# A change to a kernel

A Trainium2 kernel in raw Bass. Each change is traced through the code before it is run; then its result is given, and at the end why.

## The inputs

From the reference program:

~~~python
D_MODEL = 1024
BATCH = 1
SEQ = 512
DEPTH = 1
CHUNK = 64
HEAD_DIM = 64
RWKV_HEADS = 8
D_RWKV = RWKV_HEADS * HEAD_DIM
DECAY_LORA = 64
ICLR_LORA = 64
DECAY_SCALE = 0.606531
GN_EPS = 64e-5
ATT_HEADS = 8
D_ATT = ATT_HEADS * HEAD_DIM
IDX_HEADS = 8
IDX_DIM = 64
TOPK_MAX = 256
Q_BLOCK = 128
NORM_EPS = 1e-6
N_RWKV_COLS = 3 * D_RWKV + DECAY_LORA + ICLR_LORA + D_RWKV
N_DSA_COLS = 3 * D_ATT + D_ATT + IDX_HEADS * IDX_DIM + IDX_DIM + IDX_HEADS
N_MERGE_COLS = 2 * D_MODEL
N_IN = N_RWKV_COLS + N_DSA_COLS + N_MERGE_COLS
RWKV_SPLITS = (D_RWKV, 2 * D_RWKV, 3 * D_RWKV, 3 * D_RWKV + DECAY_LORA,
               3 * D_RWKV + DECAY_LORA + ICLR_LORA)
DSA_SPLITS = (D_ATT, 2 * D_ATT, 3 * D_ATT, 4 * D_ATT,
              4 * D_ATT + IDX_HEADS * IDX_DIM,
              4 * D_ATT + IDX_HEADS * IDX_DIM + IDX_DIM)
_first_inputs = first_inputs
_narrow_inputs = first_inputs
GRID_W = 64
CTX_LEN = 256
D_MIX = D_MODEL
CONV_CH = D_MIX // 2
CONV_WIDTH = 31
def setup_inputs(seed=0):
    out = dict(first_inputs(seed))
    for name, value in second_inputs(seed + 1).items():
        if name != "x":
            out[name + "_2"] = value
    for name, value in third_inputs(seed + 2).items():
        if name != "x":
            out[name + "_3"] = value
    return out
def setup_inputs(seed=0):
    import zlib
    import numpy as np
    out = dict(_drawn_inputs(seed))
    spreads = {}
    factors = {'q_gain': 5.89,
     'k_gain': 7.6,
     'b_mod_2': 2.92,
     'norm_mix_g_2': 8.0,
     'conv_b_2': 7.84,
     'conv_ln_g_2': 8.0,
     'conv_ln_b_2': 8.0,
     'rpb_2': 8.0,
     'norm_ffn_g_2': 6.184}
    for name, (base, spread) in spreads.items():
        noise = np.random.default_rng([zlib.crc32(name.encode()), seed]).standard_normal(out[name].shape)
        drawn = base * np.exp(spread * noise) if base else spread * noise
        out[name] = jnp.asarray(drawn.astype(out[name].dtype))
    for name, factor in factors.items():
        out[name] = (out[name] * factor).astype(out[name].dtype)
    return out
~~~

## The kernel

This version passes the check below. Parts that the changes do not touch are left out, as marked.

~~~python
from contextlib import ExitStack, nullcontext
import numpy as np
import concourse.bass as bass
from concourse import mybir
F32 = mybir.dt.float32
ALU = mybir.AluOpType
ACT = mybir.ActivationFunctionType
AXX = mybir.AxisListType.X
MUL, ADD, SUB, MAX, MIN = ALU.mult, ALU.add, ALU.subtract, ALU.max, ALU.min
P = 128
T = 512
D = 1024
KD = D // P
TB = T // P
L = 256
HD = 64
BIG = 1e30
BANKS = 8
# ... lines 19 to 25 stand in the diff
E_ = 16
CAP = 64
FE = 2048
class Counter:
    def __init__(self, sem):
        self.sem, self.total, self.base = sem, 0, 0
# ... lines 32 to 34 left out
    def at(self, n):
        return self.base + n
# ... lines 37 to 39 left out
    def __call__(self, ins, sig=None, step=1):
        sig = sig or self.own
# ... lines 42 to 45 left out
    def after(self, sig, n):
        self.eng.wait_ge(sig.sem, sig.at(n))
# ... lines 48 to 63 left out
def mask_arrays():
# ... lines 65 to 76 left out
    half = {"L16": (row > col) & c16, "L": row > col, "U16": (row < col) & c16, "Uoff": (row < col) & ~c16,
            "I": row == col, "quarter": row % 32 == col}
    return np.concatenate([m[k].astype(np.float32) for k in MASKS] + [half[k].astype(np.float32) for k in HALF_MASKS], 1)
class Chip:
    def __init__(self, nc, ctx, arrays, plan):
        self.nc, self.ctx, self.A, self.plan = nc, ctx, arrays, plan
        def sb(name, shape, dt=F32):
            return ctx.enter_context(nc.sbuf_tensor(name, shape, dt))
        self.xT = sb("xT", [P, KD, T])
# ... lines 86 to 97 left out
        self.ps = ctx.enter_context(nc.psum_tensor("ps", [P, BANKS, 512], F32))
        self.S = {}
# ... lines 100 to 106 left out
        first = len(block1_plan(arrays) + block2_mixer_plan(arrays))
# ... lines 108 to 120 left out
    def counter(self, name):
        if name not in self.S:
            self.S[name] = Counter(self.ctx.enter_context(self.nc.semaphore(name)))
        return self.S[name].rebase()
    def counters(self, *names):
        return [self.counter(n) for n in names]
    def v(self, name, i=0, n=None):
        a, w = AT[name]
        return self.vec[:, a + i:a + i + (n or 1)]
# ... lines 130 to 137 left out
    def slot(self, i, n=1, kt=None):
        a = self.W[:, i:i + n, :].rearrange("p s n -> p (s n)")
        return a.rearrange("p (k t) -> p k t", t=T)
# ... lines 141 to 145 left out
    def stream(self, sp, upto):
        upto = min(upto, len(self.plan))
        while self.issued < upto:
# ... lines 149 to 152 left out
            sources, kt, c = self.plan[i]
            before = [j for j in range(i) if self.slot_of[j] == self.slot_of[i] and self.plan[j] is not None]
            if before:
                sp.wait_ge(*self.free_at[before[-1]])
            sig = self.loaded[self.slot_of[i]]
            dst = self.block_view(i)
            for src, c0, n in sources:
# ... lines 160 to 165 stand in the diff
            self.arrived[i] = (sig.sem, sig.total)
            self.issued += 1
# ... lines 168 to 170 left out
    def weight_parts(self, i):
        w = self.block_view(i)
# ... lines 173 to 180 left out
    def block_view(self, i):
        _, kt, c = self.plan[i]
        return self.slots[self.slot_of[i]][:, 0:kt * c].rearrange("p (k c) -> p k c", k=kt)
    def block_wait(self, eng, i):
        eng.wait_ge(*self.arrived[i])
def blocks(w, c0, c1):
    kt = w.shape[0] // P
# ... lines 188 to 193 left out
def joined(w, parts):
    c, sources = 0, []
    for c0, c1 in parts:
# ... lines 197 to 201 left out
def weight_sum(ch, i, n):
    def part(v, dve):
        (a11, a12, a21, a22), (s1, s2, s3, s4) = ch.weight_parts(i)
        if n == 0:
            ch.block_wait(dve, i)
        out, x, y, op = ((s1, a21, a22, ADD), (s2, s1, a11, SUB), (s3, a11, a21, SUB), (s4, a12, s2, SUB))[n]
        v(dve.tensor_tensor(out, x, y, op), ch.S["weight_sums"])
# ... lines 209 to 211 left out
def activation_sum(ch, n, source=None):
    def part(v, dve):
        (b11, b12, b21, b22), (t1, t2, t3, t4) = ch.activation_parts(source)
        out, x, y = ((t1, b12, b11), (t2, b22, t1), (t3, b22, b12), (t4, t2, b21))[n]
        v(dve.tensor_tensor(out, x, y, SUB), ch.S["h_sums"])
    return part
def activation_sums(ch, source=None):
    return seq(*[activation_sum(ch, n, source) for n in range(4)])
PRODUCTS = (1, 6, 7, 5, 3, 4, 2)
PLAIN_FIRST = (1, 2, 6, 7, 5, 3, 4)
def seven_tiles(ch, tiles, b, natural, dst, before=None, plain_first=False):
# ... lines 223 to 246 left out
def seven_into_stream(ch, tiles, b, n, source, room, gains=None):
# ... lines 248 to 254 left out
    def into(v, dve, out, x, gain, sig=None):
# ... lines 256 to 261 left out
        def part(v, dve, ps, sig):
            into(v, dve, out, taken(ps), gain, sig)
# ... lines 264 to 268 left out
        def part(v, dve, ps, sig):
            v(dve.tensor_tensor(u, u, taken(ps), op))
            into(v, dve, out, u, gain, sig)
# ... lines 272 to 278 left out
STREAM_DONE = [2, 3, 0, 1, 6, 7, 4, 5]
def norm_beside_seven(norm, beside, summed=True):
    vector_done = norm.ch.S["tile_vector_done"]
    def squares(done, *parts):
        def part(a, act):
            a.after(vector_done, done)
            for square in parts:
                square(a, act)
        return part
    beside.add(5, scalar=squares(6, norm.square(0), norm.square(1)), vector=None)
    beside.add(6, scalar=squares(7, norm.square(2), norm.square(3)), vector=norm.gather(1))
    beside.add(7, vector=seq(norm.gather(2), norm.gather(3)))
    beside.add(12, scalar=squares(13, norm.square(4), norm.square(5), norm.square_quarter(0)))
    beside.add(12, vector=seq(norm.gather(4), norm.gather(5)))
    beside.add(13, norm.sum_quarters if summed else None, squares(14, norm.square_quarter(1)))
def quarters(x, natural=False):
    if natural:
        return x[:, 0:2, 0:L], x[:, 2:4, 0:L], x[:, 0:2, L:2 * L], x[:, 2:4, L:2 * L]
    return x[:, 0:2, 0:L], x[:, 0:2, L:T], x[:, 2:4, 0:L], x[:, 2:4, L:T]
# ... lines 298 to 302 left out
def project(ch, nblocks, tiles, ahead=None, extra_sync=None, vector_first=None, vector_after=None, scalar_after=None,
            banks=BANKS, tensor_beside={}, vector_beside={}, scalar_beside={}, norm=None, normed_from=0, order=None, split=None,
            joined=None):
    nc = ch.nc
    first = ch.used
    R = banks
    order = order or list(range(R))
# ... lines 310 to 315 left out
    def shape(t):
        b, kind, where, src, ntok, _ = t
# ... lines 318 to 328 left out
    with nullcontext(joined) if joined else nc.Block() as block:
        @block.sync
        def _(sp):
            if extra_sync:
                extra_sync(sp)
            ch.stream(sp, first + nblocks + ahead)
        @block.tensor
        def _(pe):
# ... lines 337 to 341 left out
            if split:
                count, half_ready, between = split
                ch.block_wait(pe, first)
                half_ready(pe)
                for n in range(count):
                    _, _, where, src, ntok, _ = tiles[n]
# ... lines 348 to 351 left out
            for n, t in enumerate(tiles):
                b, kind, where, src, ntok, ev = t
                i = first + b if b is not None else None
                if b is not None and b != last:
                    ch.block_wait(pe, i)
# ... lines 357 to 451 left out
    ch.used = first + nblocks
# ... lines 453 to 463 left out
        dst, bias, first = bands[i]
        n = dst.shape[2]
        def part(v, dve, ps, sig):
            v(dve.tensor_tensor(dst, ps.rearrange("p (g r) -> p g r", r=32)[:, :, first:first + n],
                                bias.unsqueeze(2).to_broadcast([P, 4, n]), ADD), sig)
# ... lines 469 to 485 left out
    dst, bias, first = band
    n = dst.shape[2]
    def part(a, act, ps, sig):
        for g in range(4):
            a(act.activation(dst[:, g, :], ps[:, 32 * g + first:32 * g + first + n], ACT.Identity, bias=bias[:, g:g + 1]),
              sig if g == 3 else None)
# ... lines 492 to 497 left out
    a(act.activation(out, src, ACT.Ln, bias=eps, scale=scale))
    a(act.activation(out, out, ACT.Exp, scale=-0.5), done)
class Norm:
    def __init__(self, ch, src, dst, ntok, gain, shift, bank, sq, room, tag="", order=None):
        self.order = order or list(range(src.shape[1]))
        self.ch, self.src, self.dst, self.n, self.gain, self.bias = ch, src, dst, ntok, gain, shift
        self.kt, self.bank = src.shape[1], ch.ps[:, bank, 0:ntok]
        self.sq, self.rstd, self.tmp = sq[:, :, 0:ntok], room[:, 0, 0:ntok], room[:, 1:3, 0:ntok]
        self.squares, self.gathered, self.sums, self.rooted, self.scaled, self.shifted = ch.counters(
            *[tag + n for n in ("norm_squares", "norm_gathered", "norm_sums", "norm_root", "norm_scaled", "norm_shifted")])
# ... lines 508 to 510 left out
        def part(a, act):
            if k >= 4:
                a.after(self.gathered, k - 3)
            a(act.square(self.room(k), self.src[:, self.order[k], :]), self.squares)
        return part
    def gather(self, k):
        def part(v, dve):
            v.after(self.squares, k + 1)
            v(dve.tensor_tensor(self.room(0), self.room(0), self.room(k), ADD), self.gathered)
        return part
    def sum(self, pe):
        pe.wait_ge(self.gathered.sem, self.gathered.at(self.kt - 2))
        pe.matmul(self.bank, self.ch.m("ones"), self.room(0), start=True, stop=False)
        pe.wait_ge(self.squares.sem, self.squares.at(self.kt))
        pe.matmul(self.bank, self.ch.m("ones"), self.room(self.kt - 1), start=False, stop=True).then_inc(self.sums.sem, 1)
        self.sums.total += 1
    def square_quarter(self, i):
        n, cols = self.order[6], slice(i * L, (i + 1) * L)
        def part(a, act):
            a(act.square(self.tmp[:, i, :].rearrange("p (m t) -> p m t", m=2), self.src[:, n:n + 2, cols]), self.squares)
# ... lines 531 to 565 left out
class ChainedNorm:
    def __init__(self, ch, gain, gain2, sq, order):
        self.ch, self.order, self.kt, self.sq = ch, order, KD, sq
        self.src, self.dst, self.g, self.g2 = ch.xT, ch.hT, gain, gain2
        self.sum_bank, self.turn_bank, self.both_rooms, self.first_room = (ch.ps[:, i, :] for i in (0, 1, 6, 7))
        self.columns, self.both = ch.sm[:, 0:16].rearrange("p (k c) -> p k c", c=2), ch.sm[:, 16:24]
        self.r1, self.t, self.r2, self.half = (ch.sm[:, 168 + 4 * i:172 + 4 * i] for i in range(4))
        self.rows = sq[0:2, 0, :]
# ... lines 574 to 584 left out
        def part(a, act):
            if k >= 4:
                a.after(self.sums, k - 3)
            a(act.square(self.sq[:, k % 4, :], self.src[:, self.order[k], :]), self.squares)
        return part
    def sum(self, k):
        def part(pe):
# ... lines 592 to 594 left out
            pe.matmul(self.sum_bank[0:2, :], self.columns[:, self.order[k], :], self.sq[:, k % 4, :], start=k == 0,
                      stop=k == KD - 1).then_inc(self.sums.sem, 1)
# ... lines 597 to 633 left out
    def spread(self, pe):
        pe.wait_ge(self.inverted.sem, self.inverted.at(1))
        for room, r in ((self.both_rooms, self.r2), (self.first_room, self.r1)):
# ... lines 637 to 639 left out
            ins.then_inc(self.spread_out.sem, 1)
# ... lines 641 to 647 left out
    def scale_stream(self, k):
        def part(v, dve):
            v.after(self.spread_out, 2)
            v(dve.scalar_tensor_tensor(self.src[:, k, :], self.src[:, k, :], self.g[:, k:k + 1], self.first_room, MUL, MUL))
        return part
    def wait(self, eng, k):
        eng.wait_ge(self.scaled.sem, self.scaled.at(k + 1))
def seq(*parts):
    def run(*engine):
        for part in parts:
            part(*engine)
    return run
# ... lines 660 to 662 left out
    def add(self, where, tensor=None, scalar=None, vector=None):
        place = int(np.floor(where))
        for parts, key, part in ((self.tensor, where, tensor), (self.scalar, place, scalar),
                                 (self.vector, place, vector)):
            if part:
                parts[key] = seq(parts[key], part) if key in parts else part
    def project(self, ch, nblocks, tiles, **options):
        project(ch, nblocks, tiles, tensor_beside=self.tensor, scalar_beside=self.scalar,
                vector_beside=self.vector, **options)
def beside_stream(norm, n0=0):
    vector_done = norm.ch.S["tile_vector_done"]
    def square(k):
        def part(a, act):
            a.after(vector_done, n0 + k + 1)
            norm.square(k)(a, act)
        return part
    kt = norm.kt
# ... lines 680 to 686 left out
    nc, A, ps = ch.nc, ch.A, ch.ps
    got_vec, got_x, got_masks = ch.counters("vectors_loaded", "x_loaded", "masks_loaded")
    zeroed, conditions, squares, sums, rooted, rows, staged, turned, ready = ch.counters(
        "conditions_zeroed", "conditions_ready", "norm_squares", "norm_sums", "norm_root", "ada_rows", "rows_staged",
        "rows_turned", "h_ready")
    sq, rstd = ch.slot(4, 2), ch.slot(6)[:, 0, :]
    for b in range(4):
        ch.free_at[b] = (rows.sem, rows.at(b + 1))
# ... lines 695 to 762 left out
    ch.used = 6
# ... lines 764 to 770 left out
    tiles = []
    for b, (dst, first) in enumerate(outs):
# ... lines 773 to 780 left out
            tiles.append((b, "T", j * P, ch.hT, T, (part_a, part_v)))
    woven, n = modulated(ch, tiles, 5, bands2(ch, 0, 5))
    at = [next(i for i, w in enumerate(woven) if w[5] is t[5]) for t in tiles]
    beside = Beside()
    load = rwkv_prepare(ch, beside, at[1:5], at[5:9], at[13:17])
    beside.project(ch, n, woven, banks=4, ahead=1, extra_sync=load)
def rwkv_prepare(ch, beside, k_at, r_at, g_at):
    ps = ch.ps
# ... lines 789 to 791 left out
    before, cum, inverse = ch.slot(8), ch.slot(5), ch.slot(10)
    aux = ch.counter("aux_loaded")
    (sq_ready, th_ready, products, lora_out, roots, cum_ready, exps, cml_ready, bonus_in) = ch.counters(
        "key_square_ready", "tanh_ready", "prep_products", "lora_read", "roots_ready", "cum_ready",
        "exps_ready", "cml_ready", "bonus_in_ready")
    by_dve = ch.S["tile_vector_done"]
    def load(sp):
        for dst, src in ((wup[0:64, :], ch.A["w_up"]), (wup[64:128, :], ch.A["a_up"])):
# ... lines 800 to 894 left out
    nc, ps = ch.nc, ch.ps
    pairs = [(ch.slot(6), ch.slot(9)), (ch.slot(7), ch.slot(10)), (ch.slot(2), ch.slot(11)),
             (ch.slot(4), ch.rslot(7))]
    turned, copied = ch.counters("turned", "turned_copied")
# ... lines 899 to 911 left out
        def _(act):
            a = Line(act, ch.S["scalar_step"])
            for n in range(16):
                a.after(turned, n + 1)
                a(act.copy(pairs[n // 4][1][:, n % 4, :], ps[:, n % 4, :]), copied)
def rwkv_within_chunks(ch):
    nc, ps = ch.nc, ch.ps
# ... lines 919 to 921 left out
    order = [0, 2, 1, 3, 4, 6, 5, 7]
# ... lines 923 to 1028 left out
                v(dve.tensor_tensor(group(INV, g), group(XD, g), wide(ch.half_mask("I")), ADD), evacuated)
# ... lines 1030 to 1056 left out
    nc, ps = ch.nc, ch.ps
# ... lines 1058 to 1113 left out
    beside = Beside()
# ... lines 1115 to 1120 left out
    tiles = [(0, "N", s * P, ch.hT, T, copy_to(v_keys[:, s, :])) for s in range(4)]
    beside.project(ch, 1, tiles, banks=2, ahead=4)
def rwkv_output(ch):
    nc, ps = ch.nc, ch.ps
# ... lines 1125 to 1131 left out
    grams, masked, y_sum, y_out, sums, cen_out, sq_out, roots = ch.counters(
        "grams", "grams_masked", "y_sum", "y_out", "y_means", "y_centred", "y_squares", "y_roots")
# ... lines 1134 to 1172 left out
        def part(pe):
            pe.wait_ge(y_out.sem, y_out.at(j + 1))
            pe.wait_ge(masked.sem, masked.at(16))
            pe.matmul(ps[:, B0 + j, :], ch.m("blk64"), yT[:, j, :], start=True, stop=True).then_inc(sums.sem, 1)
            sums.total += 1
        return part
    def square_mean(j):
        def part(pe):
            pe.wait_ge(sq_out.sem, sq_out.at(j + 1))
            pe.matmul(ps[:, B0 + j, :], ch.m("blk64"), sq[j], start=True, stop=True).then_inc(sums.sem, 1)
            sums.total += 1
# ... lines 1184 to 1205 left out
        def part(a, act):
            a.after(y_sum, j + 1)
            a(act.copy(yT[:, j, :], ps[:, B0 + 4 + j % 2, :]), y_out)
# ... lines 1209 to 1220 left out
    beside = Beside()
# ... lines 1222 to 1229 left out
    tiles = [(3 * b, "T", j * P, ch.hT, T, copy_to(dst[:, j, :])) for b, dst in ((0, q), (1, k)) for j in range(4)]
    beside.project(ch, 4, tiles, banks=2, ahead=1)
def head_norm(ch, beside, places, tiles, mask, width, bank, sq, rt, eps_col=0):
    ps = ch.ps
    squares, sums, roots, normed = ch.counters("hn_squares", "hn_sums", "hn_roots", "hn_normed")
    def square(i):
        def part(a, act):
            if i >= 4:
                a.after(sums, i - 3)
            a(act.square(sq[:, i % 4, :], tiles[i][0]), squares)
# ... lines 1240 to 1257 left out
        def part(v, dve):
            x, gain = tiles[i]
            v.after(roots, i + 1)
            v(dve.reciprocal(rt[:, i % 4, :], rt[:, i % 4, :]))
            v(dve.scalar_tensor_tensor(x, x, gain, rt[:, i % 4, :], MUL, MUL), normed)
# ... lines 1263 to 1269 left out
    def __init__(self, ch, units, scale, bank, width, room, sinks=False):
        self.ch, self.units, self.scale, self.sinks = ch, units, scale, sinks
# ... lines 1272 to 1455 left out
        def part(pe):
            if i == 0:
                self.score(pe, 0)
            self.score(pe, i + 1)
            self.turn(pe, i - 2, 0)
            self.values(pe, i - 3)
            self.turn(pe, i - 2, 1)
# ... lines 1463 to 1624 left out
def block1(ch):
# ... lines 1626 to 1646 left out
            def part(v, dve, ps, sig, n=4 * b + j):
                v(dve.tensor_tensor(merged[:, n, :], ps, ga[:, n, :], MUL), sig)
# ... lines 1649 to 1653 left out
            def part(v, dve, ps, sig, n=4 * b + j):
                v(dve.tensor_tensor(tmp[:, n % 4, :], ps, gb[:, n, :], MUL), sig)
                v(dve.tensor_tensor(merged[:, n, :], merged[:, n, :], tmp[:, n % 4, :], ADD))
# ... lines 1657 to 1672 left out
    def load(sp):
        sp.dma_start(ctxT, ch.A["ctxT"].rearrange("(k p) t -> p k t", p=P)).then_inc(aux.sem, 16)
# ... lines 1675 to 1699 left out
    def part(v, dve):
        for o, j, c, g in ((24, 8, 0, "norm_mix_g_2"), (32, 8, 1, "norm_mix_g_2"), (40, 32, 0, "norm_ffn_g_2")):
            v(dve.scalar_tensor_tensor(ch.sm[:, o:o + 8], ch.mod2[:, j:j + 8, c], 1.0, ch.v(g, 0, 8), ADD, MUL))
# ... lines 1703 to 1753 left out
def neighbourhood_attention(ch, block, finish_convolution):
# ... lines 1755 to 1760 left out
    def load(sp):
        softened = att.softened
        for h in range(2, 8):
            if h >= 4:
                sp.wait_ge(softened.sem, softened.at(8 * (h // 2 - 1)))
            sp.dma_start(tab[h % 4], ch.A["rpb"][:, h * 896:(h + 1) * 896]).then_inc(loaded.sem, 16)
            loaded.total += 16
            sp.wait_ge(loaded.sem, loaded.total)
    pairs, both = [], (slice(0, 64), slice(64, 128))
    for j in range(4):
# ... lines 1771 to 1778 left out
        for s in range(4):
            c0 = (6 - 2 * s) * 64
# ... lines 1781 to 1788 left out
    multiplied, there = ch.counters("context_values", "context_values_there")
# ... lines 1790 to 1799 left out
        def part(a, act):
            a.after(multiplied, s + 1)
            a(act.copy(v[:, 4 + s, :], ch.ps[:, 7 - s, :]), there)
        return part
    def context_there(pe):
        pe.wait_ge(there.sem, there.at(2))
# ... lines 1806 to 1815 left out
def block2_mixer(ch, norm):
# ... lines 1817 to 1824 left out
    def load_tables(sp):
        norm.wait(sp, KD - 1)
        for h in range(2):
            sp.dma_start(ch.slot(10).rearrange("p a t -> p (a t)")[:, h * 896:(h + 1) * 896],
                         ch.A["rpb"][:, h * 896:(h + 1) * 896]).then_inc(loaded.sem, 16)
            loaded.total += 16
            sp.wait_ge(loaded.sem, loaded.total)
# ... lines 1832 to 1847 left out
    project(ch, 5, tiles, banks=7, vector_first=clear_ends, vector_after=seq(centre, scale), norm=norm,
            normed_from=4, ahead=2, extra_sync=load_tables, tensor_beside={20: total, 22: square_total},
            scalar_beside={20: square, 22: take_root}, vector_beside=vector_beside)
    neighbourhood_attention(ch, ch.used - 1, finish)
    both, tiles, out = ch.slot(7, 2), [], ch.used
# ... lines 1853 to 1857 left out
    def load(sp):
        sp.dma_start(wr, ch.A["w_router_2"].rearrange("(k p) e -> p k e", p=P)).then_inc(aux.sem, 16)
# ... lines 1860 to 1891 left out
def route(ch, norm, block, ntiles):
# ... lines 1893 to 1900 left out
    best = ch.sm[0:E_, 152:160]
    st = ch.sm[:, 96:100]
    rstd = ch.sm[:, 104:108]
    wide, rooted = (x.unsqueeze(2).to_broadcast([P, 4, E_]) for x in (st, rstd))
    ready, evicted = ch.S["tile_ready"], ch.S["tile_vector_done"]
# ... lines 1906 to 1913 stand in the diff
        sp.wait_ge(ready.sem, ready_all)
        ch.stream(sp, ch.used + len(ch.slots))
    @block.tensor
    def _(pe):
# ... lines 1918 to 1942 left out
        pe.wait_ge(roots.sem, roots.at(1))
        for s in range(4):
            ins = pe.transpose(ps[:, 0, 2 * s:2 * s + 2], root[:, s * P:(s + 1) * P], ch.m("ident")[0:2, 0:2])
        ins.then_inc(roots_turned.sem, 1)
# ... lines 1947 to 1955 left out
        for i in range(2):
# ... lines 1957 to 1961 left out
            ins.then_inc(spread.sem, 1)
# ... lines 1963 to 1978 left out
    def _(act):
# ... lines 1980 to 2004 left out
    def _(dve):
# ... lines 2006 to 2025 left out
        v(dve.tensor_scalar(sel, ps[:, 6, 0:64], 0.0, None, ALU.is_lt), marked)
        v.after(counted, 1)
# ... lines 2028 to 2033 stand in the diff
    aff, place = (ch.slot(2)[:, 3, 128 + 64 * i:192 + 64 * i].rearrange("p (s e) -> p s e", e=E_) for i in (0, 1))
    oh = ch.slot(3)[:, 0, 0:256].rearrange("p (s c) -> p s c", c=CAP)
    pw = ch.slot(3)[:, 1, :].rearrange("p (s c) -> p s c", c=P)
    pwT = ch.slot(3)[:, 2, :]
    xs = ch.slot(3)[:, 3, :].rearrange("p (t q c) -> p t q c", q=2, c=CAP)
    sil, hid = ch.slot(4)[:, 0:2, :], ch.slot(4)[:, 2:4, :]
    hidT = ch.slot(5)[:, 0:2, :].rearrange("p a (t q c) -> p a t q c", q=2, c=CAP)
    y, xn = ch.slot(5)[:, 2, :], ch.slot(5)[:, 3, :]
    iota = ch.m("iota")
# ... lines 2043 to 2061 stand in the diff
        return a.rearrange("p (t r) -> p r t", t=4)
    @block.sync
    def _(sp):
        ch.stream(sp, first + 12 * E_ + RING3)
    @block.tensor
    def _(pe):
# ... lines 2068 to 2085 left out
        def turn_scatter(e):
            pe.wait_ge(pw_ready.sem, pw_ready.at(e + 1))
            if e > 0:
                pe.wait_ge(added.sem, added.at(8 * e))
            for s in range(4):
                ins = pe.transpose(ps[:, 5, s * P:(s + 1) * P], pw[:, s, :], ch.m("ident"))
            ins.then_inc(pw_turned.sem, 1)
            pw_turned.total += 1
        def gate_or_up(e, u, i):
            b = first + 12 * e + 4 * u + i
            w = ch.block_view(b)
            if i == 0 and e > 0:
                if u == 0:
                    pe.wait_ge(silus.sem, silus.at(2 * e))
                else:
                    pe.wait_ge(hid_ready.sem, hid_ready.at(2 * e))
            ch.block_wait(pe, b)
            for t in range(2):
                for n in range(2):
                    for h in range(2):
                        c0 = 1024 * n + 512 * h
                        ins = pe.matmul(ps[64 * h:64 * h + 64, 1 + 2 * u + n, :], xs[:, 2 * (i % 2) + t, i // 2, :],
                                        w[:, t, c0:c0 + 512], start=i == 0 and t == 0, stop=i == 3 and t == 1)
            ins.then_inc(gate_up.sem, 1)
            gate_up.total += 1
        def scatter(e, m):
            if m == 0:
# ... lines 2113 to 2127 stand in the diff
        turn_gathered(0)
        for e in range(E_):
            pe.wait_ge(xs_ready.sem, xs_ready.at(e + 1))
            for i in range(4):
                gate_or_up(e, 0, i)
                if e > 0:
                    scatter(e - 1, i)
# ... lines 2135 to 2140 left out
            for p in range(2):
                pe.wait_ge(hid_ready.sem, hid_ready.at(2 * e + p + 1))
                if p == 1:
                    pe.wait_ge(pwT_ready.sem, pwT_ready.at(e + 1))
                for t in range(4):
                    ins = pe.transpose(ps[:, 6 - p, t * P:(t + 1) * P], hid[:, p, t * P:(t + 1) * P], ch.m("ident"))
                ins.then_inc(turned.sem, 1)
# ... lines 2148 to 2154 stand in the diff
                    pe.wait_ge(hidT_ready.sem, hidT_ready.at(2 * e + 1 + i // 2))
                ch.block_wait(pe, b)
                for t in range(4):
                    for q in range(2):
                        ins = pe.matmul(ps[64 * q:64 * q + 64, 7, :], hidT[:, i // 2, t, i % 2, :],
                                        w[:, t, q * 512:(q + 1) * 512], start=i == 0 and t == 0,
                                        stop=i == 3 and t == 3)
                ins.then_inc(down.sem, 1)
# ... lines 2163 to 2173 stand in the diff
        def take_turned(e):
            a.after(xs_turned, e + 1)
            a(act.copy(xs, ps[:, 0, :].rearrange("p (t q c) -> p t q c", q=2, c=CAP)), xs_ready)
        take_turned(0)
        for e in range(E_):
# ... lines 2179 to 2201 left out
    def _(dve):
# ... lines 2203 to 2221 left out
        def hidden(e, p):
            v.after(gate_up, 8 * e + 8)
            v.after(silus, 2 * e + p + 1)
# ... lines 2225 to 2232 stand in the diff
        selectors(0)
        gathered_rows(0)
        norm.prepare(v, dve)
        for e in range(E_):
            if e > 0:
                add(e - 1)
            if e + 1 < E_:
                selectors(e + 1)
            hidden(e, 0)
# ... lines 2242 to 2254 stand in the diff
    w = blocks(A["w_in_2"], 0, 2560)
    return [w[3], w[0], w[1], w[2], w[4]] + blocks(A["w_out_2"], 0, D)
def block2_plan(A):
    out = block2_mixer_plan(A)
    for e in range(E_):
        for w in (A["w_gate_2"][e], A["w_up_2"][e]):
            for q in range(2):
# ... lines 2262 to 2269 stand in the diff
    u, z = ch.slot(0, 2), ch.slot(4, 2)
    v = ch.slot(2, 2).rearrange("p a t -> p (a t)").rearrange("p (s d) -> p s d", d=D)
    c = ch.slot(6, 2).rearrange("p a t -> p (a t)")
    gain, shift, bs, ws = c[:, 0:D], c[:, D:2 * D], c[:, 2 * D:2 * D + 512], c[:, 2 * D + 512:3 * D]
# ... lines 2274 to 2278 left out
    def load(sp):
        sp.dma_start(c[:, 0:3 * D], ch.A["gmlp"]).then_inc(loaded.sem, 16)
        loaded.total += 16
    def variances(s):
        def part(line, dve):
            for i in range(2):
                line(dve.bn_stats(stats[:, s, i, :], v[:, s, i * 512:(i + 1) * 512]))
            line(dve.bn_aggr(mv[:, s, :], stats[:, s].rearrange("p i c -> p (i c)")),
                 var_ready if s == 3 else None)
# ... lines 2288 to 2332 left out
def window_attention(ch):
# ... lines 2334 to 2339 left out
    def load(sp):
        sp.dma_start(band[:, 0:768], ch.A["band"]).then_inc(loaded.sem, 16)
        loaded.total += 16
    units = []
    for h in range(8):
# ... lines 2345 to 2349 left out
        for s in range(4):
            t0, t1 = max(s - 1, 0), min(s + 2, 4)
            n, c0 = (t1 - t0) * P, 128 if s == 0 else 0
# ... lines 2353 to 2379 left out
            def part(v, dve, ps, sig, n=per * b + j):
                v(dve.tensor_tensor(ch.xT[:, n, :], ps, ch.xT[:, n, :], ADD), sig)
# ... lines 2382 to 2392 left out
def silu_quarter(ch, x, done):
    by_dve = ch.S["tile_vector_done"]
    def part(a, act):
# ... lines 2396 to 2424 stand in the diff
    for b in range(2):
        seven_tiles(ch, tiles, b, False, quarters(q[:, 4 * b:4 * b + 4, :]))
# ... lines 2427 to 2434 left out
    bounds, gates = odd_bounds(ch)
# ... lines 2436 to 2439 left out
    norm = Norm(ch, ch.xT, ch.hT, T, [ch.v("norm_g_odd_3", i) for i in range(8)], None, 7, ch.slot(9), ch.slot(0),
                order=STREAM_DONE)
# ... lines 2442 to 2470 left out
def odd_tail(ch, G):
    ps, Z, natural = ch.ps, ch.slot(4), ch.slot(8)
    rooted, scaled, turned, complete, summed = ch.counters("tail_rooted", "tail_scaled", "tail_turned", "tail_heads_done",
                                                           "odd_summed")
    sums, roots = (x[:, 8:16] for x in head_roots(ch))
    banks = (5, 6, 7, 3)
# ... lines 2477 to 2482 left out
        def part(v, dve):
            v.after(rooted, 1)
            head_scaled(ch, v, dve, h, scaled)
        return part
    def turn(h):
        def part(pe):
            if h >= 2:
                pe.wait_ge(scaled.sem, scaled.at(h - 1))
# ... lines 2491 to 2497 left out
        def part(v, dve):
            v.after(turned, h + 1)
            v(dve.scalar_tensor_tensor(Z[:, h, :], ps[:, banks[h], :], ch.v("hgrn_head_norm_g_3", 4 * G + h), Z[:, h, :],
                                       MUL, MUL), complete)
# ... lines 2502 to 2507 left out
def odd_group(ch, G, norm, block):
    ps = ch.ps
    F, B, I, Z = [ch.slot(i) for i in (1, 2, 3, 4)]
# ... lines 2511 to 2515 left out
        return homes[d][i // 4][:, i % 4, :].rearrange("p (h v) -> p h v", v=P)
    def state(d, c):
# ... lines 2518 to 2528 stand in the diff
    tF, tB, tI, tS = 0, 7, 14, 21
    tQ = tS + ns
    tZ = tQ + 7
    tiles = []
    seven_tiles(ch, tiles, 0, False, quarters(F), plain_first=not G)
    seven_tiles(ch, tiles, 1, False, quarters(B))
# ... lines 2535 to 2541 left out
        def part(a, act):
            x = quarters((F, B)[d])[quarter]
            a.after(by_dve, 6 * d + done)
            a(act.activation(x, x, ACT.Sigmoid), sigmoids)
# ... lines 2546 to 2557 left out
        def part(a, act):
            x = quarters(Z)[quarter]
            a.after(by_dve, doneQ + done)
            a(act.activation(x, x, ACT.Silu), silus)
        return part
    def multiply(quarter, n):
        def part(v, dve):
            v.after(silus, n)
            for d in range(2):
                x = quarters(qd[d])[quarter]
                v(dve.tensor_tensor(x, x, quarters(Z)[quarter], MUL), queried if d else None)
        return part
    def open_gate(quarter, done):
        def part(a, act):
            x = quarters(Z)[quarter]
            a.after(by_dve, doneZ + done)
            a(act.activation(x, x, ACT.Silu))
        return part
    def turn(d):
        def part(pe):
            pe.wait_ge(ended.sem, ended.at(d + 1))
            if d:
                pe.wait_ge(natural.sem, natural.at(4))
# ... lines 2581 to 2587 left out
    def products(i):
        def part(pe):
            if i == 0:
                pe.wait_ge(natural.sem, natural.at(8))
# ... lines 2592 to 2603 left out
    def gram(h):
        def part(pe):
            if h == 0:
                pe.wait_ge(queried.sem, queried.at(4))
# ... lines 2608 to 2613 left out
            ins.then_inc(grams.sem, 1)
# ... lines 2615 to 2637 left out
        def part(a, act):
            a.after(bounds, 4 * d + 4)
            x = (F, B)[d]
            a(act.activation(x, x, ACT.Ln), logged)
        return part
    def exponents(d):
        def part(a, act):
            a.after(scanned, d + 1)
            x = (F, B)[d]
            a(act.activation(qd[d], x, ACT.Exp))
            a(act.activation(ed[d], x, ACT.Exp, scale=-1.0), decayed)
        return part
    def to_natural(d):
        def part(a, act):
            a.after(turned, d + 1)
            for s in range(4):
                a(act.copy(ed[d][:, s, :], ps[:, 3 + s, :]), natural)
        return part
    def square(h):
        def part(a, act):
            a.after(summed, h + 1)
            head_squares(ch, a, act, h, None)
        return part
    def root(h):
        def part(a, act):
            sums, roots = (x[:, 4 * h:4 * h + 4] for x in head_roots(ch))
            inverse_root(a, act, roots, sums, 1.0 / P, ch.eps[:, 0:1], rooted)
# ... lines 2665 to 2676 left out
        def part(v, dve):
            v.after(decayed, d + 1)
            v(dve.tensor_copy(end[d].rearrange("p (j c) -> p j c", c=8),
                              qd[d].rearrange("p j (c t) -> p j c t", t=64)[:, :, :, 0 if d else 63]))
            v(dve.tensor_tensor(kd[d], kd[d], ed[d], MUL))
        return part
    def end_keys(d):
        def part(v, dve):
            v(dve.tensor_tensor(ed[d].rearrange("p j (c t) -> p (j c) t", t=64),
                                kd[d].rearrange("p j (c t) -> p (j c) t", t=64),
                                end[d].unsqueeze(2).to_broadcast([P, 32, 64]), MUL), ended)
# ... lines 2688 to 2714 left out
        def part(v, dve):
            v.after(rooted, h + 1)
            head_scaled(ch, v, dve, h, done)
# ... lines 2718 to 2766 left out
def odd_layer(ch, norm):
# ... lines 2768 to 2770 left out
    roots, scale, turn, gate, heads = odd_tail(ch, 3)
    return add_to_stream(ch, ch.slot(4), 8, 1, Norm(
        ch, ch.xT, ch.xT, T, [ch.v("final_norm_g_3", i) for i in range(8)], None, 7, ch.slot(0), ch.slot(1)),
# ... lines 2774 to 2780 stand in the diff
           + blocks(A["w_out_even_3"][D:2 * D, :], 0, D))
    w, o = A["w_in_odd_3"], A["w_out_odd_3"]
    last = [([(o[G * 512:(G + 1) * 512, :].rearrange("(k p) c -> p k c", p=P), 0, D)], 4, D) for G in range(4)]
# ... lines 2784 to 2799 left out
def write_out(ch, norm, out):
    done = ch.counter("output_written")
    rows = out.rearrange("(k p) t -> p k t", p=P)
    with ch.nc.Block() as block:
        @block.scalar
        def _(act):
            norm.root(Line(act, ch.S["scalar_step"]), act)
        @block.vector
        def _(dve):
            norm.scale(Line(dve, ch.S["vector_step"]), dve)
        @block.sync
        def _(sp):
            for k in range(0, KD, 2):
                norm.wait(sp, k + 1)
                sp.dma_start(rows[:, k:k + 2, :], ch.xT[:, k:k + 2, :]).then_inc(done.sem, 16)
            sp.wait_ge(done.sem, 16 * (KD // 2))
# ... lines 2816 to 2850 left out
def kernel(**inputs):
# ... lines 2852 to 2855 left out
    A = {n: nc.dram_tensor("in_" + n, a.shape, F32, kind="ExternalInput").ap() for n, a in arrays.items()}
# ... lines 2857 to 2860 left out
~~~

## The check

Each version is built for the chip and then run in the instruction-level simulator with its race detector on. The run must end, and the outputs must be finite and agree with the reference within bounds. A version can fail by a data race, a semaphore race, a deadlock, NaN or inf, wrong values, a read of memory that it has not written, or a refusal by the build. The simulator fills memory that was never written with NaN and refuses most reads of bytes that still belong to an earlier tile.

## Change 1, to the kernel above

~~~diff
--- before.py
+++ after.py
@@ -19,7 +19,7 @@
 RING = 4
 RING3 = 3
 CHAIN_BLOCK = 16
-EVEN_SUMMED = (0, 1, 2, 3, 4, 5, 6, 7, 11, 12, 13, 14)
+EVEN_SUMMED = (1, 2, 3, 4, 5, 6, 7, 11, 12, 13, 14)
 ODD_SUMMED = [0, 1, 2, 3, 4] + [6 * G - 1 + i for G in range(1, 4) for i in (0, 1, 2, 4, 5)]
 SLOT = 4096
 DECAY = 0.606531
@@ -160,6 +160,8 @@
                 if len(src.shape) == 2:
                     dst = self.slots[self.slot_of[i]][:, 0:kt * c]
                     sp.dma_start(dst, src).then_inc(sig.sem, 16)
+                elif src.shape[1] < kt:
+                    sp.dma_start(dst[:, c0:c0 + src.shape[1], 0:n], src).then_inc(sig.sem, 16)
                 else:
                     sp.dma_start(dst[:, :, c0:c0 + n], src).then_inc(sig.sem, 16)
                 sig.total += 16
@@ -1906,8 +1908,8 @@
     ready_all, evicted_all = ready.at(ntiles), evicted.at(ntiles)
     (quarter_logits, quarters_taken, logits, roots, roots_turned, inverted, turned, copied, softmax_steps, expd, aff_turned,
      diagonals, spread, taken, chosen, chosen_turned, marked, counted) = ch.counters(
-        "router_quarters", "scores", "router_logits", "norm_root", "roots_turned", "norm_inverted", "route_turned",
-        "route_copied", "route_steps", "route_exp", "affinities_turned", "gain_diagonals", "gains_spread", "gains_taken",
+        "router_quarters", "scores", "router_logits", "norm_root", "roots_turned", "norm_inverted", "turned",
+        "turned_copied", "route_steps", "route_exp", "affinities_turned", "gain_diagonals", "gains_spread", "gains_taken",
         "maxima_ready", "places_turned", "rows_staged", "rows_turned")
     @block.sync
     def _(sp):
@@ -2028,6 +2030,7 @@
         v(dve.tensor_tensor(place, ps[:, 1, 128:192].rearrange("p (s e) -> p s e", e=E_),
                             sel.rearrange("p (s e) -> p s e", e=E_), MUL))
     return (copied, copied.at(8)), (taken, taken.at(2))
+LAST_ORDER = [0, 2, 1, 3, 4, 6, 5, 7]
 def experts(ch, block, rows_there, gains_there):
     nc, ps = ch.nc, ch.ps
     hN = ch.slot(0, 2).rearrange("p a t -> p (a t)").rearrange("p (s d) -> p s d", d=D)
@@ -2043,19 +2046,20 @@
     gain, shift = ch.slot(2)[:, 0, :], ch.slot(2)[:, 1, :]
     first = ch.used
     scatter_order = [0, 4, 1, 5, 2, 6, 3, 7]
-    norm = ChainedNorm(ch, ch.v("norm_final_g_2", 0, 8), ch.v("norm_g_even_3", 0, 8), ch.slot(0), scatter_order)
+    norm = ChainedNorm(ch, ch.v("norm_final_g_2", 0, 8), ch.v("norm_g_even_3", 0, 8), ch.slot(0), LAST_ORDER)
+    raw = ch.slot(8, 2)
     (oh_ready, gathered, xn_ready, xs_turned, xs_ready, gate_up, silus, hid_ready, turned, hidT_ready, down, y_ready,
-     pw_ready, pw_turned, pwT_ready, scattered, added) = ch.counters(
+     pw_ready, pw_turned, pwT_ready, scattered, added, raw_ready) = ch.counters(
         "onehot_ready", "gathered", "gathered_rows", "gathered_turned", "xs_ready", "gate_up_done", "silus",
         "hidden_ready", "hidden_turned", "hiddenT_ready", "down_done", "y_ready", "scatter_ready", "scatter_turned",
-        "scatterT_ready", "scattered", "residual_added")
+        "scatterT_ready", "scattered", "residual_added", "raw_ready")
     for e in range(E_):
         for i in range(8):
             ch.free_at[first + 12 * e + i] = (gate_up.sem, gate_up.at(8 * e + i + 1))
         for i in range(4):
             ch.free_at[first + 12 * e + 8 + i] = (down.sem, down.at(4 * e + i + 1))
     def scatter_banks(e, m):
-        return ((5, 6), (1, 2), (3, 4), (5, 7))[m] if e == E_ - 1 else (5, 6)
+        return ((5, 6), (1, 2), (3, 7), (5, 6))[m] if e == E_ - 1 else (5, 6)
     def strided(a):
         return a.rearrange("p (r t) -> p r t", t=4)
     def by_tile(a):
@@ -2113,15 +2117,40 @@
                 pe.wait_ge(y_ready.sem, y_ready.at(e + 1))
                 pe.wait_ge(pwT_ready.sem, pwT_ready.at(e + 1))
                 pe.wait_ge(hidT_ready.sem, hidT_ready.at(2 * e + 2))
-                if e == E_ - 1:
-                    pe.wait_ge(hid_ready.sem, hid_ready.at(2 * E_))
-            elif e < E_ - 1:
+            else:
                 pe.wait_ge(added.sem, added.at(8 * e + 2 * m))
-            elif m == 3:
+            for q in range(2):
+                rows = slice(64 * q, 64 * q + 64)
+                pe.matmul(ps[:, scatter_banks(e, m)[q], :], y[rows, m * P:(m + 1) * P], pwT[rows, :], start=True,
+                          stop=True).then_inc(scattered.sem, 1)
+                scattered.total += 1
+        def last_down(i):
+            b, half, part = first + 12 * (E_ - 1) + 8 + i, i // 2, i % 2
+            w = ch.block_view(b)
+            if half == 0:
+                pe.wait_ge(hidT_ready.sem, hidT_ready.at(2 * (E_ - 1) + 1 + part))
+            ch.block_wait(pe, b)
+            bank = (7, 4)[half]
+            for j in range(2):
+                for t in range(4):
+                    for q in range(2):
+                        ins = pe.matmul(ps[64 * q:64 * q + 64, bank, 0:256], hidT[:, part, t, j, :],
+                                        w[:, 4 * j + t, q * 256:(q + 1) * 256], start=part == 0 and j == 0 and t == 0,
+                                        stop=part == 1 and j == 1 and t == 3)
+            ins.then_inc(down.sem, 1)
+            down.total += 1
+        def last_scatter(m):
+            e, half = E_ - 1, m // 2
+            pe.wait_ge(y_ready.sem, y_ready.at(e + 1 + half))
+            if m == 0:
+                pe.wait_ge(pwT_ready.sem, pwT_ready.at(e + 1))
+                pe.wait_ge(hidT_ready.sem, hidT_ready.at(2 * e + 2))
+            if m == 3:
                 pe.wait_ge(added.sem, added.at(8 * e + 2))
             for q in range(2):
                 rows = slice(64 * q, 64 * q + 64)
-                pe.matmul(ps[:, scatter_banks(e, m)[q], :], y[rows, m * P:(m + 1) * P], pwT[rows, :], start=True,
+                c0 = 256 * half + P * (m % 2)
+                pe.matmul(ps[:, scatter_banks(e, m)[q], :], y[rows, c0:c0 + P], pwT[rows, :], start=True,
                           stop=True).then_inc(scattered.sem, 1)
                 scattered.total += 1
         gather(0)
@@ -2148,7 +2177,7 @@
                 turned.total += 1
             if e > 0:
                 pe.wait_ge(y_ready.sem, y_ready.at(e))
-            for i in range(4):
+            for i in range(4 if e < E_ - 1 else 0):
                 b = first + 12 * e + 8 + i
                 w = ch.block_view(b)
                 if i % 2 == 0:
@@ -2163,11 +2192,15 @@
                 down.total += 1
                 if i == 1 and e + 1 < E_:
                     turn_gathered(e + 1)
-        for m in range(4):
-            scatter(E_ - 1, m)
-        for k in range(KD):
+        for i in range(3):
+            last_down(i)
+        for m in range(2):
+            last_scatter(m)
+        last_down(3)
+        for k in range(4):
             norm.sum(k)(pe)
-        norm.turn(pe)
+        for m in range(2, 4):
+            last_scatter(m)
     @block.scalar
     def _(act):
         a = Line(act, ch.S["scalar_step"])
@@ -2225,8 +2258,9 @@
             if e > 0:
                 v.after(turned, 2 * e - 1 + p)
             v(dve.tensor_tensor(by_tile(hid[:, p, :]), strided(sil[:, p, :]), strided(ps[:, 3 + p, :]), MUL), hid_ready)
-        def add(e):
-            for i, n in enumerate(scatter_order):
+        def add(e, some=range(8)):
+            for i in some:
+                n = (LAST_ORDER if e == E_ - 1 else scatter_order)[i]
                 v.after(scattered, 8 * e + i + 1)
                 v(dve.scalar_tensor_tensor(ch.xT[:, n, :], ps[:, scatter_banks(e, i // 2)[i % 2], :],
                                            ch.mod2[:, 40 + n, 0:1], ch.xT[:, n, :], MUL, ADD), added)
@@ -2242,13 +2276,23 @@
             hidden(e, 1)
             if e + 1 < E_:
                 gathered_rows(e + 1)
-            v.after(down, 4 * e + 4)
-            v(dve.tensor_copy(y, ps[:, 7, :]), y_ready)
-        add(E_ - 1)
+            if e + 1 < E_:
+                v.after(down, 4 * e + 4)
+                v(dve.tensor_copy(y, ps[:, 7, :]), y_ready)
+        for half in range(2):
+            v.after(down, 4 * (E_ - 1) + 2 * half + 2)
+            v(dve.tensor_copy(y[:, 256 * half:256 * half + 256], ps[:, (7, 4)[half], 0:256]), y_ready)
+            add(E_ - 1, range(4 * half, 4 * half + 4))
         for n in range(2):
-            weight_sum(ch, first + 12 * E_, n)(v, dve)
+            weight_sum(ch, first + 12 * E_ + 1, n)(v, dve)
+    @block.gpsimd
+    def _(pool):
+        for i, n in enumerate(LAST_ORDER):
+            pool.wait_ge(added.sem, added.at(8 * (E_ - 1) + i + 1))
+            pool.tensor_scalar(raw[:, n, :], ch.xT[:, n, :], norm.both[:, n:n + 1], None, MUL).then_inc(raw_ready.sem, 1)
+            raw_ready.total += 1
     ch.used = first + 12 * E_
-    return norm
+    return even_start(ch, norm, raw, raw_ready, block)
 def block2(ch, norm):
     return block2_mixer(ch, norm)
 def block2_mixer_plan(A):
@@ -2262,8 +2306,12 @@
                 rows = w[512 * q:512 * q + 512, :].rearrange("(p t) c -> p (t c)", t=4)
                 out += [([(rows[:, h * SLOT:(h + 1) * SLOT], 0, FE)], 2, FE) for h in range(2)]
         for i in range(4):
-            w = A["w_down_2"][e, i * 512:(i + 1) * 512, :].rearrange("(p t) c -> p (t c)", t=4)
-            out.append(([(w, 0, D)], 4, D))
+            if e < E_ - 1:
+                w = A["w_down_2"][e, i * 512:(i + 1) * 512, :].rearrange("(p t) c -> p (t c)", t=4)
+                out.append(([(w, 0, D)], 4, D))
+            else:
+                rows = [A["w_down_2"][e, j * 512:(j + 1) * 512, i // 2 * 512:(i // 2 + 1) * 512] for j in (i % 2 * 2, i % 2 * 2 + 1)]
+                out.append(([(w.rearrange("(p t) c -> p t c", t=4), 4 * j, 512) for j, w in enumerate(rows)], 8, 512))
     return out
 def even_gating(ch, beside, n0):
     ps = ch.ps
@@ -2396,29 +2444,55 @@
         a.after(by_dve, done)
         a(act.activation(x, x, ACT.Silu))
     return part
-def even_layer(ch, norm):
+def even_start(ch, norm, raw, raw_ready, block):
     u, z = ch.slot(0, 2), ch.slot(4, 2)
     v = ch.slot(2, 2).rearrange("p a t -> p (a t)").rearrange("p (s d) -> p s d", d=D)
+    roots = ch.slot(11)[:, 0, :]
+    there = ch.counter("roots_there")
     tiles = []
     first = ch.used
     beside = Beside()
     ch.counter("h_sums")
-    beside.add(-1, tensor=norm.spread, vector=activation_sums(ch))
+    def raw_wait(k):
+        def part(pe):
+            n = max(LAST_ORDER.index(i) for i in range(k + 1))
+            pe.wait_ge(raw_ready.sem, raw_ready.at(n + 1))
+        return part
+    def take_roots(a, act):
+        a.after(norm.spread_out, 1)
+        a(act.copy(roots, norm.both_rooms), there)
+    for j in range(4):
+        def part(v_, dve, ps, sig, j=j):
+            v_.after(there, 1)
+            v_(dve.tensor_tensor(u[:, j, :], ps, roots, MUL), sig)
+        tiles.append((0, "T", j * P, raw, T, (None, part)))
+    for k in range(KD):
+        beside.add(-1 + k / KD, raw_wait(k))
+    beside.add(-1 + 6 / KD, seq(norm.sum(4), norm.sum(5)))
+    beside.add(-1 + 7 / KD, seq(norm.sum(6), norm.sum(7)))
+    beside.add(2 / KD, norm.turn)
+    beside.add(7 / KD, norm.spread)
+    beside.add(-1, None, take_roots, activation_sums(ch))
     for n in (2, 3):
-        beside.add(-1, vector=weight_sum(ch, first, n))
-    dsts = [(u[:, 4 * b:4 * b + 4, :], False) for b in range(2)]
+        beside.add(-1, vector=weight_sum(ch, first + 1, n))
+    dsts = [(u[:, 4:8, :], False)]
     dsts += [(v[:, :, b * 512:(b + 1) * 512], True) for b in range(2)]
     dsts += [(z[:, 4 * b:4 * b + 4, :], False) for b in range(2)]
-    for b, (dst, natural) in enumerate(dsts):
-        seven_tiles(ch, tiles, b, natural, quarters(dst, natural), plain_first=b == 0)
+    for i, (dst, natural) in enumerate(dsts):
+        b, n0 = i + 1, 4 + 7 * i
+        seven_tiles(ch, tiles, b, natural, quarters(dst, natural), plain_first=b == 1)
         for n in range(4):
-            beside.add(7 * b + 1 + n, vector=weight_sum(ch, first + b + 1, n))
+            beside.add(n0 + 1 + n, vector=weight_sum(ch, first + b + 1, n))
         if b >= 4:
             for n, quarter in quarters_done(b):
-                beside.add(7 * b + n, scalar=silu_quarter(ch, quarters(dst)[quarter], 6 * b + n))
+                beside.add(n0 + n, scalar=silu_quarter(ch, quarters(dst)[quarter], 4 + 6 * i + n))
     for k in range(KD):
-        beside.add(8 + k, vector=norm.scale_stream(k))
-    beside.project(ch, 6, tiles, banks=6, norm=norm)
+        beside.add(5 + k, vector=norm.scale_stream(k))
+    beside.project(ch, 6, tiles, banks=6, norm=norm, normed_from=4, order=[2, 4, 3, 5, 0, 1], joined=block)
+    return norm
+def even_layer(ch):
+    u = ch.slot(0, 2)
+    tiles = []
     q, kv = ch.slot(9, 2), ch.slot(11)
     vb = kv[:, 2:4, :].rearrange("p a t -> p (a t)").rearrange("p (s c) -> p s c", c=256)
     tiles = []
@@ -2518,11 +2592,11 @@
         return piece(d, c - 1 if d == 0 else c)
     aT = [piece(0, 7), piece(1, 7)]
     by_dve = ch.S["tile_vector_done"]
-    sigmoids, bounds, silus, queried = ch.counters("f_sigmoids", "f_bounded", "q_silus", "q_multiplied")
+    sigmoids, bounds, silus, queried = ch.counters("f_sigmoids", "f_bounded", "silus", "q_multiplied")
     logged, scanned, decayed, ended = ch.counters("f_logged", "decay_scanned", "decay_exponents", "end_keys_ready")
     turned, natural, kv, stepped, grams, masked, summed, rooted, done = ch.counters(
-        "end_keys_turned", "end_keys_natural", "kv_products", "states_stepped", "odd_grams", "odd_masked",
-        "odd_summed", "odd_rooted", "odd_heads_done")
+        "end_keys_turned", "end_keys_natural", "kv_products", "state_ready", "grams", "grams_masked",
+        "odd_summed", "y_roots", "odd_heads_done")
     tail = odd_tail(ch, G - 1) if G else None
     first = ch.used
     ns, b0 = (8, 1) if G else (0, 0)
@@ -2774,7 +2848,7 @@
         {-1: seq(gate(0), gate(1), scale(2), scale(3), gate(2), gate(3))}, roots, tensor_first=seq(turn(0), turn(1)),
         order=[0, 1, 2, 6, 3, 4, 5], split=(4, heads(2), {1: seq(turn(2), turn(3)), 3: heads(4)}))
 def block3(ch, norm):
-    norm = even_layer(ch, norm)
+    norm = even_layer(ch)
     return odd_layer(ch, norm)
 def block3_plan(A):
     out = (blocks(A["w_in_even_3"], 0, 5632) + blocks(A["w_out_even_3"][0:D, :], 0, D)
~~~

### Trace

1. Hunks in order.
- `EVEN_SUMMED` loses 0.
- `stream` gains a branch for 3-D sources with fewer k rows than the block.
- Two route counters become "turned" and "turned_copied".
- `experts` gets `LAST_ORDER`, `raw = ch.slot(8, 2)`, the counter `raw_ready` and new last-expert scatter banks (5,6),(1,2),(3,7),(5,6).
- The PE gets `last_down` (banks 7 and 4) and `last_scatter`. `norm.sum` 0..3 stays in experts; sums 4..7 and `norm.turn` move to the even projection.
- The DVE copies y in halves. GpSimd writes `raw`. `experts` ends in `even_start`, joined to its block.
- The last expert's down plan is cut by output half.
- The even start makes block 0 plain tiles over `raw`, uses `roots` in slot 11 and bank order 2,4,3,5,0,1.
- Odd counters are renamed.

2. Does the new stream branch place the down weights where `last_down` reads them? For i=0, half=0 and rows j=0,1; for i=1, j=2,3; for i=3, half=1 and j=2,3. Each source is [128,4,512] against kt=8, so `dst[:, c0:c0 + 4, 0:n]` fills k 0..3 and then 4..7, which is 4096 elements, one `SLOT`. The PE reads `w[:, 4 * j + t, q * 256:...]` with `hidT[:, part, t, j, :]`. The old form was `hidT[:, i // 2, t, i % 2, :]` for row block i = 2*part+j, so the pairing is kept. Both DMAs add 16 to `sig.total`, and `arrived` takes the final total.

3. Channels: y column 256*half+x on rows 64q holds channel 512*half+256*q+x. `last_scatter(m)` takes c0=256*half+128*(m%2), so it produces xT tile 4*half+2*q+m%2. For m=0: 0,2; m=1: 1,3; m=2: 4,6; m=3: 5,7. This equals `LAST_ORDER`, which `add` and `ChainedNorm` both take.

4. Counts for e=15. `y_ready` reaches 15 through `if e + 1 < E_`, then 16 and 17 by halves. `last_scatter` waits 16 for m=0,1 and 17 for m=2,3. Half 0 waits down 62, half 1 waits 64. `last_down(i)` increments to 61, 62, 63, 64, and `free_at` for block i names the same 61..64. The DVE's first four adds wait scattered 121..124, issued before `last_down(3)`. No cycle appears: `last_down(3)` waits only for its DMA, and its slot's former block has been consumed by an earlier PE instruction.

5. Are the last-expert PSUM banks free? Bank 7 in `last_down(0)`: `pe.wait_ge(y_ready.sem, y_ready.at(e))` precedes it. Bank 4 held up-projection n=1; `hidden(15,1)` read it, and the PE waited `hid_ready.at(2 * e + p + 1)` before transposing. Banks 5,6 for m=0: the waits on `pwT_ready` and `hidT_ready` cover the transposes' readers. Banks 1,2 held the gates read by the silus, which precede `hid_ready`. Banks 3,7 for m=2: bank 3's reader is `hidden(15,0)`, bank 7's is the half-0 copy, covered by y_ready 17. Banks 5,6 for m=3: `added.at(8 * e + 2)` covers their two adds. The y halves are disjoint columns, so copying half 1 does not touch what scatters 0 and 1 read.

6. The even tiles follow on the PE. Tile 0 writes bank 2, whose last reader is add index 3. `raw_wait(0)` gives only added index 0, which looks short. However, `norm.sum(3)` came earlier and needs the fourth square, a square of xT[3], after the fourth add; the ACT wait for it is among omitted lines. With that wait, bank 2 is free. Tile 1, bank 4: y_ready 17 covers it. Tiles 2 and 3, banks 3 and 5: `raw_wait(7)` means all eight raw rows and hence all adds. Tile 4, bank 0, held the sums; the root and turn precede it, and `normed_from=4` gates it. Tile 5, bank 1, held the turned sums, read before `inverted`, which `spread` waits for.

7. Does reordering the norm deadlock? PE: sums 4,5 at -1+6/8; sums 6,7 at -1+7/8; turn at 2/8; spread at 7/8. Squares 4..7 need adds 4..7, whose scatters were issued already, and sums 1..4, also issued. Turn needs the ACT copy of the sums, which needs eight sums. Spread needs the DVE inversion, which needs turn. Tiles 0 and 1 need no evacuation with six banks. `take_roots` sits at ACT place -1 and waits for spread; the ACT root must be earlier. The old code had `norm.turn` at the end of experts; the root is expected in lines not shown.

8. The GpSimd operands: `raw` and xT are SBUF, `norm.both` is `ch.sm[:, 16:24]`, SBUF [P,1]; all legal. `norm.prepare` is earlier on the DVE than the final adds, and Pool waits for those adds. `raw_wait(k)` maximum positions: k=0→1, k=1→3, k=2→3, k=3→4, k=4→5, k=5→7, k=6→7, k=7→8, so each matmul's row exists. Pool rows are not read by Pool, so the cross-core warning does not bite.

9. Can `scale_stream` overwrite xT while Pool reads it? It waits `spread_out` 2; spread follows the PE's wait for raw_ready 8. Ordered. Can u, slot 0, overwrite the norm's squares and rows? The evacuation waits `there`, after spread, after sums and turn on the PE. Ordered too.

10. `take_roots` reads bank 6 on ACT after spread_out 1, while the DVE's `norm.scale` probably also reads `both_rooms`. The Trainium skill's PSUM page says two engines on one bank and quadrant collide, even read against read. The scale lines are omitted, so whether that overlap exists, or is ordered, is not shown. This remains the one unclosed hardware concern; neither access writes, so no data hazard between bytes exists.

11. Vector counts: block 0 gives 4 evacuations, each seven-product block 6, and the silus use `4 + 6 * i + n`: for b=4, i=3 this is 22+n; for b=5, 28+n. The places are n0=4+7*i. Weight sums start at first+1 in experts (n=0,1) and continue at -1 (2,3), matching the removed 0 in `EVEN_SUMMED`; how that list is consumed is not shown. Block first+1 is within the experts stream reach of three blocks.

12. Renamed counters are rebased; within each printed counters call no name repeats. In odd_group "silus", "grams", "state_ready" and "y_roots" belong to phases already finished. The aliasing of slots 8, 9 and 11 with sum rooms rests on omitted allocations.

13. The visible indices, banks and waits agree. The riskiest new access is tile 0's bank 2 write after the last scatter, closed by `norm.sum(3)` through the squares; next is the bank 6 copy shared with the DVE. A pass is forecast, with a bank conflict or unseen aliasing as the leading alternative.

Verdict before the run: it passes the check (chance of passing: 66 in 100).

### Result

The version failed with a data race.

~~~text
PsumBankConflict: PSUM bank conflict (core 0): Activation READ(ps) and the earlier DVE READ(ps) both use PSUM bank 6, partitions 0-31, and nothing orders them: the earlier instruction is DVE instruction #1354 and engine Activation is only synchronized with DVE instructions through #1353.
Prior Instruction I-13725 : DVE TensorScalarPtr wait:S[norm_spread]>=1 out=[dt.float32@hT_set:[[4096, 128], [1, 512]]] in=[dt.float32@xT_set:[[4096, 128], [1, 512]], dt.float32@small_set+16:[[192, 128], [1, 1]], dt.float32@ps_set+3072:[[4096, 128], [1, 512]]] op0=AluOpType.mult reverse0=False op1=AluOpType.mult reverse1=False apply_transpose=False is_tensor_scalar_addr=False is_scalar_tensor_tensor=True is_tensor_tensor_scan=False negate_second_output=False  update:S[norm_scaled]++1
Current Instruction I-13650 : ACT TensorCopy wait:S[norm_spread]>=1 out=[dt.float32@work_set+22528:[[24576, 128], [1, 512]]] in=[dt.float32@ps_set+3072:[[4096, 128], [1, 512]]]  update:S[roots_there]++1
~~~

## Trying a fix

Step 10 named this fault: `take_roots`, the Activation read I-13650, and the DVE read I-13725 of `norm.both_rooms` each wait only `norm_spread` >= 1, so bank 6 has two unordered readers. A repair must order them; the DVE reads already increment `norm_scaled`.

~~~diff
--- before.py
+++ after.py
@@ -2461,4 +2461,5 @@
     def take_roots(a, act):
         a.after(norm.spread_out, 1)
+        norm.wait(act, KD - 1)
         a(act.copy(roots, norm.both_rooms), there)
     for j in range(4):
~~~

The copy now waits for `norm_scaled` to reach 8, after every DVE read of bank 6 in the scaling. Tiles 0 to 3 still wait `roots_there`. The new risk is a cycle if a scaling step stood behind their evacuation; `activation_sums` at place -1 reads `ch.hT`, so the scaling likely comes first. Bank 7 has only DVE readers in the printed lines. A second fault among the reused slots or banks weighs more. Chance of passing: 77 in 100.

The patched version passed the check.

The run confirms that nothing else in the change fails the check; the patched version was not run on a chip. The patch cures the conflict. `a.after(norm.spread_out, 1)`, kept above the new wait, is now redundant. The copy can no longer start before the scaling ends. "Bank 7 has only DVE readers in the printed lines" holds for `first_room` only: `act.copy(v[:, 4 + s, :], ch.ps[:, 7 - s, :])` reads bank 7 at s=0. That the scaling comes before the evacuations was a guess at left-out lines.

## Why change 1 failed

The deciding rule is the one that step 10 took from the Trainium skill's PSUM page: accesses of two engines to one bank and quadrant must be ordered, reads against reads included. Before the change there was no `take_roots`, so this ACT copy could not meet the scaling. On a chip an overlap raises `PSUM_COLLISION` and status 1004, and colliding readers mostly get wrong data, which here would enter `roots` or hT.

The trace in hindsight. Step 10 found the pair and the bank, and even cited read against read, then let it go with "neither access writes, so no data hazard between bytes exists". The check counts a PSUM bank conflict as a failure, and the rule needs no writer. Step 13 then ranked the bank 2 write above it and forecast a pass.

The body of the scale was left out, but the printed lines point to it. `self.dst` is `ch.hT`, `spread` puts `r2` in bank 6, `wait` counts `scaled`, and `scale_stream` reads the other room. That left the scaling into hT as the likely reader of bank 6. `take_roots` waits only for `spread_out`, which the PE increments, so no printed wait puts the copy after the DVE's reads.

The raw positions, the y and down counts and the scatter banks are right when recounted.

To carry over. When a change gives a PSUM bank a second reader on another engine, look for a wait, or a chain of waits, that orders the two readers. A shared wait on the producer does not order them with each other, and a read against a read in one bank and quadrant is still a conflict when nothing orders them.
